# Strassen driver reworked into a pipelined pair schedule, with deferred low-half subtractions and key/value projection work moved inside it

A Trainium2 kernel in Tile, reviewed for correctness before it was run.

## The reference

~~~python
import jax, jax.numpy as jnp
from jax import lax
import numpy as np
D_MODEL = 1024
BATCH = 1
SEQ = 1024
DEPTH = 1
CHUNK = 64
MEM_LEN = 256
CONV_DIM = D_MODEL
CONV_WIDTH = 3
SB_HEADS = 16
SB_HEAD_DIM = 64
SB_DIM = SB_HEADS * SB_HEAD_DIM
SB_BLOCK = 128
X_HEADS = 4
X_HEAD_DIM = 256
X_DIM = X_HEADS * X_HEAD_DIM
N_BRANCH = 3
D_FF = 4 * D_MODEL
EPS = 1e-6
IN_SPLITS = [CONV_DIM, CONV_DIM, CONV_DIM, SB_DIM, SB_DIM, SB_DIM, X_DIM, N_BRANCH * D_MODEL]
IN_COLS = int(sum(IN_SPLITS))
kernel_name = "hybrid_conv_stickbreaking_memxattn_block"
def rms_norm(x, g):
    xf = x.astype(jnp.float32)
    y = xf * lax.rsqrt(jnp.mean(xf * xf, axis=-1, keepdims=True) + EPS)
    return (y * g.astype(jnp.float32)).astype(x.dtype)
def causal_depthwise_conv(u, w):
    c = u.shape[-1]
    return lax.conv_general_dilated(
        u, w.astype(u.dtype)[:, None, :], window_strides=(1,),
        padding=[(CONV_WIDTH - 1, 0)],
        dimension_numbers=("NWC", "WIO", "NWC"),
        feature_group_count=c)
def stick_breaking_attention(q, k, v):
    seq = q.shape[2]
    scale = q.shape[-1] ** -0.5
    outs = []
    for start in range(0, seq, SB_BLOCK):
        end = start + SB_BLOCK
        qb = q[:, :, start:end]
        kb = k[:, :, :end]
        vb = v[:, :, :end]
        z = jnp.einsum("bhqd,bhkd->bhqk", qb, kb).astype(jnp.float32) * scale
        t_idx = start + jnp.arange(SB_BLOCK)[:, None]
        s_idx = jnp.arange(end)[None, :]
        past = s_idx < t_idx
        log_beta = jax.nn.log_sigmoid(z)
        log_1mb = jnp.where(past, jax.nn.log_sigmoid(-z), 0.0)
        between = lax.cumsum(log_1mb, axis=3, reverse=True) - log_1mb
        a = jnp.where(past, jnp.exp(log_beta + between), 0.0)
        outs.append(jnp.einsum("bhqk,bhkd->bhqd", a.astype(vb.dtype), vb))
    return jnp.concatenate(outs, axis=2)
def memory_cross_attention(xq, mem_n, w_mem_kv, q_norm_g, k_norm_g):
    b, s, _ = xq.shape
    m = mem_n.shape[1]
    q = xq.reshape(b, s, X_HEADS, X_HEAD_DIM)
    kv = mem_n @ w_mem_kv
    k, v = jnp.split(kv, 2, axis=-1)
    k = k.reshape(b, m, X_HEADS, X_HEAD_DIM)
    v = v.reshape(b, m, X_HEADS, X_HEAD_DIM)
    q = rms_norm(q, q_norm_g)
    k = rms_norm(k, k_norm_g)
    scores = jnp.einsum("bqhd,bkhd->bhqk", q, k).astype(jnp.float32) * (X_HEAD_DIM ** -0.5)
    p = jax.nn.softmax(scores, axis=-1).astype(v.dtype)
    o = jnp.einsum("bhqk,bkhd->bqhd", p, v)
    return o.reshape(b, s, X_DIM)
def setup_inputs(seed: int = 0) -> dict:
    key = jax.random.key(seed)
    ks = jax.random.split(key, 20)
    f32 = jnp.float32
    def nrm(k, shape, fan_in):
        return jax.random.normal(k, shape, f32) * (fan_in ** -0.5)
    def gain(k, shape):
        return 1.0 + 0.02 * jax.random.normal(k, shape, f32)
    L = DEPTH
    return {
        "x": jax.random.normal(ks[0], (BATCH, SEQ, D_MODEL), f32),
        "mem": jax.random.normal(ks[1], (BATCH, MEM_LEN, D_MODEL), f32),
        "g_mix": gain(ks[2], (L, D_MODEL)),
        "g_mem": gain(ks[3], (L, D_MODEL)),
        "w_in": nrm(ks[4], (L, D_MODEL, IN_COLS), D_MODEL),
        "conv_w": nrm(ks[5], (L, CONV_WIDTH, CONV_DIM), CONV_WIDTH),
        "w_conv_out": nrm(ks[6], (L, CONV_DIM, D_MODEL), CONV_DIM),
        "w_sb_out": nrm(ks[7], (L, SB_DIM, D_MODEL), SB_DIM),
        "q_norm_g": gain(ks[8], (L, X_HEAD_DIM)),
        "k_norm_g": gain(ks[9], (L, X_HEAD_DIM)),
        "w_mem_kv": nrm(ks[10], (L, D_MODEL, 2 * X_DIM), D_MODEL),
        "w_x_out": nrm(ks[11], (L, X_DIM, D_MODEL), X_DIM),
        "w_out": nrm(ks[12], (L, D_MODEL, D_MODEL), D_MODEL),
        "g_mlp": gain(ks[13], (L, D_MODEL)),
        "w_up": nrm(ks[14], (L, D_MODEL, D_FF), D_MODEL),
        "w_down": nrm(ks[15], (L, D_FF, D_MODEL), D_FF),
    }
def reference(x, mem, g_mix, g_mem, w_in, conv_w, w_conv_out, w_sb_out, q_norm_g,
              k_norm_g, w_mem_kv, w_x_out, w_out, g_mlp, w_up, w_down):
    b, s, d = x.shape
    split_idx = list(np.cumsum(IN_SPLITS)[:-1])
    for l in range(DEPTH):
        h = rms_norm(x, g_mix[l])
        proj = h @ w_in[l]
        c_h, c_b, c_c, sq, sk, sv, xq, gate_pre = jnp.split(proj, split_idx, axis=-1)
        y_conv = (c_b * causal_depthwise_conv(c_c * c_h, conv_w[l])) @ w_conv_out[l]
        to_heads = lambda t: t.reshape(b, s, SB_HEADS, SB_HEAD_DIM).transpose(0, 2, 1, 3)
        o_sb = stick_breaking_attention(to_heads(sq), to_heads(sk), to_heads(sv))
        y_sb = o_sb.transpose(0, 2, 1, 3).reshape(b, s, SB_DIM) @ w_sb_out[l]
        mem_n = rms_norm(mem, g_mem[l])
        y_x = memory_cross_attention(xq, mem_n, w_mem_kv[l], q_norm_g[l], k_norm_g[l]) @ w_x_out[l]
        gates = jax.nn.sigmoid(gate_pre.astype(jnp.float32)).astype(x.dtype)
        gates = gates.reshape(b, s, N_BRANCH, d)
        merged = gates[:, :, 0] * y_conv + gates[:, :, 1] * y_sb + gates[:, :, 2] * y_x
        x = x + merged @ w_out[l]
        h2 = rms_norm(x, g_mlp[l])
        x = x + jnp.square(jax.nn.relu(h2 @ w_up[l])) @ w_down[l]
    return x
_drawn_inputs = setup_inputs
def setup_inputs(seed=0):
    import zlib
    import numpy as np
    out = dict(_drawn_inputs(seed))
    spreads = {}
    factors = {'g_mix': 2.896, 'g_mem': 8.0, 'q_norm_g': 8.0, 'k_norm_g': 8.0, 'g_mlp': 12.154}
    for name, (base, spread) in spreads.items():
        noise = np.random.default_rng([zlib.crc32(name.encode()), seed]).standard_normal(out[name].shape)
        drawn = base * np.exp(spread * noise) if base else spread * noise
        out[name] = __import__('jax').numpy.asarray(drawn.astype(out[name].dtype))
    for name, factor in factors.items():
        out[name] = (out[name] * factor).astype(out[name].dtype)
    return out
~~~

## The kernel before

This version passed the check below.

Parts that the change does not touch are left out, as marked.

~~~python
from contextlib import ExitStack
import numpy as np
import concourse.bass as bass
import concourse.tile as tile
from concourse import mybir
from concourse.masks import make_identity
from concourse._compat import with_exitstack
F32 = mybir.dt.float32
F32R = mybir.dt.float32r
AF = mybir.ActivationFunctionType
ALU = mybir.AluOpType
AX = mybir.AxisListType
P = 128
T = 1024
D = 1024
M = 256
KT = D // P
NPAIR = 8
NXH = 4
NM = M // P
FF = 4096
NQ = 4
EPS = 1e-6
C_CONV, C_GMIX, C_GMEM, C_GMLP, C_GQ, C_GK, C_N = 0, 24, 32, 40, 48, 50, 52
CT_H, CT_B, CT_C, CT_Q, CT_K, CT_XQ, CT_G = 0, 8, 16, 24, 32, 48, 56
N_PAGES = 40
# ... lines 27 to 29 left out
def block_kernel(ctx, tc, x, mem, small, w_in, w_v, w_kv, w_co, w_so, w_xo, w_out, w_up, w_dn, out):
    nc = tc.nc
    const = ctx.enter_context(tc.tile_pool(name="const", bufs=1))
    rawp = ctx.enter_context(tc.tile_pool(name="rawp", bufs=4))
    whlp = ctx.enter_context(tc.tile_pool(name="whlp", bufs=3))
    pgp = ctx.enter_context(tc.tile_pool(name="pgp", bufs=N_PAGES))
    stp = ctx.enter_context(tc.tile_pool(name="stp", bufs=8))
    hpp = ctx.enter_context(tc.tile_pool(name="hpp", bufs=3))
    ps_d = ctx.enter_context(tc.tile_pool(name="ps_d", bufs=3, space=bass.MemoryType.PSUM))
    ps_z = ctx.enter_context(tc.tile_pool(name="ps_z", bufs=2, space=bass.MemoryType.PSUM))
    ps_t = ctx.enter_context(tc.tile_pool(name="ps_t", bufs=2, space=bass.MemoryType.PSUM))
    ps_o = ctx.enter_context(tc.tile_pool(name="ps_o", bufs=1, space=bass.MemoryType.PSUM))
    dram = ctx.enter_context(tc.tile_pool(name="dram", bufs=1, space=bass.MemoryType.DRAM))
# ... lines 43 to 46 left out
    def page(dt=F32R, shape=(P, 1024)):
        return pgp.tile(list(shape), dt, tag="pg", name=nm("pg"))
    def stat(n):
        return stp.tile([P, n], F32, tag=f"st{n}", name=nm("st"))
    def pd():
        return ps_d.tile([P, 512], F32, tag="d", name=nm("d"))
    def pz():
        return ps_z.tile([P, 512], F32, tag="z", name=nm("z"))
    def pt():
        return ps_t.tile([P, 512], F32, tag="t", name=nm("t"))
    def po():
        return ps_o.tile([P, 512], F32, tag="o", name=nm("o"))
    def load(src):
        raw = rawp.tile([P, 1024], F32, tag="raw", name=nm("raw"))
        nc.sync.dma_start(out=raw, in_=src)
        return raw
    pin = [True]
    def split_w(raw, hl):
        a = nc.scalar.copy(hl[0], raw)
        b = nc.vector.tensor_tensor(out=hl[1], in0=raw, in1=f32v(hl[0]), op=ALU.subtract)
        if pin[0]:
            tc.keep_in_program_order(a)
            tc.keep_in_program_order(b)
    def halves(raw, paged=False):
        if paged:
            hl = (page(), page())
        else:
            w = whlp.tile([P, 2, 1024], F32R, tag="whl", name=nm("whl"))
            hl = (w[:, 0, :], w[:, 1, :])
        split_w(raw, hl)
        return hl
    def unit(src, paged=False):
        return halves(load(src), paged)
    def split(src, hi, lo, scale=None):
        if scale is None:
            nc.scalar.copy(hi, src)
            nc.vector.tensor_tensor(out=lo, in0=src, in1=f32v(hi), op=ALU.subtract)
        else:
            nc.scalar.activation(hi, src, AF.Copy, scale=scale)
            nc.vector.scalar_tensor_tensor(
                out=lo, in0=src, scalar=scale, in1=f32v(hi), op0=ALU.mult, op1=ALU.subtract
            )
    def mm3(ps, pairs):
        n = len(pairs)
        for i, ((ah, al), (bh, bl)) in enumerate(pairs):
            nc.tensor.matmul(ps, lhsT=ah, rhs=bh, start=i == 0, stop=False)
            nc.tensor.matmul(ps, lhsT=ah, rhs=bl, start=False, stop=False)
            nc.tensor.matmul(ps, lhsT=al, rhs=bh, start=False, stop=i == n - 1)
    def cut(hl, a, b):
        return (hl[0][:, a:b], hl[1][:, a:b])
    ident = const.tile([P, P], F32, name="ident")
    make_identity(nc, ident)
    sm = const.tile([P, C_N], F32, name="sm")
    nc.sync.dma_start(out=sm, in_=small)
    mhalf = const.tile([P, 8], F32, name="mhalf")
    nc.vector.memset(mhalf, -0.5)
    ones = const.tile([P, 1], F32, name="ones")
    nc.vector.memset(ones, 1.0)
    zero = const.tile([P, 1], F32, name="zero")
    nc.vector.memset(zero, 0.0)
    def rstd(ss, n, dim):
# ... lines 108 to 111 left out
        r = stat(n)
        nc.gpsimd.tensor_tensor(out=r, in0=a, in1=mhalf[:, 0:n], op=ALU.pow)
        return r
    def normed(src):
        ss = stat(1)
        xn = page(F32)
        nc.scalar.activation(xn, src, AF.Square, accum_out=ss)
        r = rstd(ss, 1, D)
        nc.vector.tensor_scalar_mul(xn, src, r)
        return xn
    def load_rows(src, r0, n):
        tiles = []
        for i in range(n):
            t = page(F32)
            nc.sync.dma_start(out=t, in_=src[r0 + i * P : r0 + (i + 1) * P, :])
            tiles.append(t)
        return tiles
    def norm_transpose(rows, dst, gcol):
        n = len(rows) * P
        for k in range(KT):
            tp = pt()
            for i, r in enumerate(rows):
                nc.tensor.transpose(tp[:, i * P : (i + 1) * P], r[:, k * P : (k + 1) * P], ident)
            hi, lo = dst(k)
            split(tp[:, 0:n], hi, lo, scale=sm[:, gcol + k : gcol + k + 1])
            yield
    def run(gen):
        for _ in gen:
            pass
    def chain(*gens):
        for g in gens:
            yield from g
    def fill(gen, n):
        for _ in range(n):
            next(gen, None)
    def weave(a, b, n=1):
        for _ in a:
            fill(b, n)
        run(b)
    def mm3_steps(ps, pairs, cuts=2):
        n = len(pairs)
        for i, ((ah, al), (bh, bl)) in enumerate(pairs):
            nc.tensor.matmul(ps, lhsT=ah, rhs=bh, start=i == 0, stop=False)
            nc.tensor.matmul(ps, lhsT=ah, rhs=bl, start=False, stop=False)
            nc.tensor.matmul(ps, lhsT=al, rhs=bh, start=False, stop=i == n - 1)
            if (i + 1) % (n // cuts) == 0:
                yield
    def project_steps(w, th, done, cuts=2):
        ps = pd()
        yield from mm3_steps(
            ps, [(cut(w, k * P, (k + 1) * P), hx(k, th)) for k in range(KT)], cuts
        )
        done(ps)
    def project(w, th):
        got = []
        for _ in project_steps(w, th, got.append):
            pass
        return got[0]
    order = tc.keep_in_program_order
    def vec(out, a, op, b):
        order(nc.vector.tensor_tensor(out=out, in0=a, in1=b, op=op))
    def act(out, in_, f=AF.Copy, **kw):
        order(nc.scalar.activation(out, in_, f, **kw))
    def flat(t):
        return t.rearrange("p a b -> p (a b)")
    def pair(dt=F32):
        return page(dt, (P, 2, 512))
    def split_o(src, hi, lo):
        act(hi, src)
        vec(lo, src, ALU.subtract, f32v(hi))
    def split_pair(t):
        hi, lo = pair(F32R), pair(F32R)
        split_o(flat(t), flat(hi), flat(lo))
        return [(hi[:, j, :], lo[:, j, :]) for j in range(2)]
    def whl_pair(src):
        w = whlp.tile([P, 2, 1024], F32R, tag="whl", name=nm("whl"))
        split_o(src, w[:, 0, :], w[:, 1, :])
        return [cut((w[:, 0, :], w[:, 1, :]), j * 512, j * 512 + 512) for j in range(2)]
    def chain_mm(ps, a, b, first=False, last=False):
        n = len(a)
        for i, ((ah, al), (bh, bl)) in enumerate(zip(a, b)):
            go = dict(skip_group_check=not first)
            m_ = nc.tensor.matmul(ps, lhsT=ah, rhs=bh, start=first and i == 0, stop=False, **go)
            if i == 0:
                order(m_)
            nc.tensor.matmul(ps, lhsT=ah, rhs=bl, start=False, stop=False, **go)
            nc.tensor.matmul(ps, lhsT=al, rhs=bh, start=False, stop=i == n - 1, **go)
    class Seconds:
        def __init__(self, gcol, keep=None):
            self.gcol, self.keep = gcol, keep
            self.h = {n: [None] * 4 for n in ("11", "21", "12", "22", "t1", "t2", "t3", "t4")}
            self.raw, self.new, self.p22 = [None] * 4, [None] * 4, None
        def tile(self, rows, k, dst):
            tp = pt()
            for i, r in enumerate(rows):
                nc.tensor.transpose(tp[:, i * P : (i + 1) * P], r[:, k * P : (k + 1) * P], ident)
            nc.scalar.activation(dst, tp, AF.Copy, scale=sm[:, self.gcol + k : self.gcol + k + 1])
        def first(self, rows):
            for kk in range(4):
                raw = self.raw[kk] = pair()
                for j in range(2):
                    self.tile(rows, kk + 4 * j, raw[:, j, :])
                    yield
                hi, lo = pair(F32R), pair(F32R)
                split(flat(raw), flat(hi), flat(lo))
                self.h["11"][kk], self.h["21"][kk] = ((hi[:, j, :], lo[:, j, :]) for j in range(2))
        def second_a(self, rows, kk):
            r0, r1, ta = self.raw[kk], pair(), pair()
            for j in range(2):
                self.tile(rows, kk + 4 * j, r1[:, j, :])
            if self.keep:
                nc.gpsimd.dma_start(out=self.keep[kk // 2][:, kk % 2, :], in_=r1[:, 0, :])
            vec(ta[:, 0, :], r1[:, 0, :], ALU.subtract, r0[:, 0, :])
            vec(ta[:, 1, :], r1[:, 1, :], ALU.subtract, ta[:, 0, :])
            self.h["t1"][kk], self.h["t2"][kk] = split_pair(ta)
            vec(r0[:, 0, :], r1[:, 1, :], ALU.subtract, r1[:, 0, :])
            vec(r0[:, 1, :], r0[:, 1, :], ALU.subtract, ta[:, 1, :])
            self.new[kk] = r1
        def second_b(self, kk):
            self.h["t3"][kk], self.h["t4"][kk] = split_pair(self.raw[kk])
            if kk % 2 == 0:
# ... lines 233 to 238 left out
    class Unit:
        def __init__(self, s1, s2, sec):
            self.s1_, self.s2_, self.h = s1, s2, sec.h
        def load(self):
            self.r1 = load(self.s1_)
            self.r2 = load(self.s2_)
        def w1(self):
            self.a11, self.a12 = whl_pair(self.r1)
        def w2(self):
            self.sa = pair()
            a21, a22 = self.r2[:, 0:512], self.r2[:, 512:1024]
            vec(self.sa[:, 1, :], a21, ALU.add, a22)
            vec(self.sa[:, 0, :], self.sa[:, 1, :], ALU.subtract, self.r1[:, 0:512])
            self.s2, self.s1 = whl_pair(flat(self.sa))
        def w3(self):
            sb = pair()
            vec(sb[:, 0, :], self.r1[:, 0:512], ALU.subtract, self.r2[:, 0:512])
            vec(sb[:, 1, :], self.r1[:, 512:1024], ALU.subtract, self.sa[:, 0, :])
            self.s3, self.s4 = whl_pair(flat(sb))
        def w4(self):
            w = pair(F32R)
            self.a22 = (w[:, 0, :], w[:, 1, :])
            split_o(self.r2[:, 512:1024], *self.a22)
        def half(self):
            return hpp.tile([P, 512], F32, tag="hp", name=nm("xh"))
        def p1(self):
            self.a, self.x0 = pd(), self.half()
            chain_mm(self.a, col4(self.a11), self.h["11"], first=True)
            act(self.x0, self.a)
        def p2(self):
            c = pz()
            chain_mm(c, col4(self.a12), self.h["21"], first=True, last=True)
            vec(self.dst(0, 0), c, ALU.add, self.x0)
            self.post(0, 0)
        def p6(self):
            chain_mm(self.a, col4(self.s2), self.h["t2"])
            self.xu = pair()
            act(self.xu[:, 0, :], self.a)
        def p5(self):
            self.c = pz()
            chain_mm(self.c, col4(self.s1), self.h["t1"], first=True)
            act(self.xu[:, 1, :], self.c)
        def p7(self):
            chain_mm(self.a, col4(self.s3), self.h["t3"])
            vec(self.dst(1, 1), self.a, ALU.add, self.xu[:, 1, :])
            self.post(1, 1)
        def p3(self):
            chain_mm(self.c, col4(self.s4), self.h["22"], last=True)
            vec(self.dst(0, 1), self.c, ALU.add, self.xu[:, 0, :])
            self.post(0, 1)
        def p4(self):
            chain_mm(self.a, col4(self.a22), self.h["t4"], last=True)
            self.direct(self.a)
        tiles = None
        def dst(self, i, j):
            if self.tiles is None:
                self.tiles = [None, None]
            if self.tiles[i] is None:
                self.tiles[i] = pair()
            return self.tiles[i][:, j, :]
        def post(self, i, j):
            pass
        def direct(self, a):
            act(self.dst(1, 0), a)
        def fin(self):
            pass
    def drive(U, extra):
        extra = iter(extra)
        def ex():
            next(extra, lambda: None)()
        NU = len(U)
        U[0].load()
        U[1].load()
        U[0].w1()
        U[1].w1()
        for u in range(2):
            ex()
            U[u].p1()
            ex()
            U[u].p2()
            U[u].w2()
        for u in range(2):
            ex()
            U[u].p6()
            ex()
            U[u].p5()
        for u in range(NU):
            un = U[u]
            nx = U[u + 1] if u + 1 < NU else None
            if u == 0:
                un.w3()
            if u < 2:
                un.w4()
            else:
                un.p1()
                U[u - 1].fin()
                un.w3()
                un.p2()
                un.w4()
            if u + 2 < NU:
                U[u + 2].load()
            if u >= 2:
                un.p6()
                un.p5()
            if u >= 1 and nx:
                nx.w1()
            un.p7()
            if u == 0:
                nx.w3()
            elif nx:
                nx.w2()
            un.p3()
            un.p4()
            if u == 0:
                un.fin()
        U[NU - 1].fin()
    q_scr = [[dram.tile([P, 1024], F32, name=f"qscr_{h}_{d2}") for d2 in range(2)] for h in range(NXH)]
    u_scr = [dram.tile([P, 1024], F32, name=f"uscr_{c}") for c in range(KT)]
    kv_scr = [[dram.tile([P, 1024], F32, name=f"kvscr_{n}_{i}") for i in range(NM)] for n in range(2)]
    h12_scr = [dram.tile([P, 2, 512], F32, name=f"h12scr_{i}") for i in range(2)]
    sec_h = Seconds(C_GMIX, h12_scr)
    def hx(k, th):
        return sec_h.h[("11", "12", "21", "22")[2 * (k // 4) + th]][k % 4]
    kv_w = {}
    def kv_load(cg):
        kv_w[cg] = [load(w_kv[cg, kp]) for kp in range(2)]
    def kv_split(cg):
        kv_w[cg] = [halves(r, kp == 1) for kp, r in enumerate(kv_w[cg])]
    def kv(cg):
        us = kv_w.pop(cg)
        to = kn if cg < 4 else vr
        for i in range(NM):
            ps = pd()[:, 0:256]
            yield from mm3_steps(
                ps,
                [
                    (cut(mem_t[k], i * P, (i + 1) * P), cut(us[k // 4], (k % 4) * 256, (k % 4) * 256 + 256))
# ... lines 376 to 378 left out
            )
            c0 = (cg % 4) * 256
            nc.scalar.copy(to[i][:, c0 : c0 + 256], ps)
    def k_norm(i):
# ... lines 383 to 392 left out
        for h in range(NXH):
            nc.vector.tensor_scalar_mul(
                kn[i][:, h * 256 : h * 256 + 256], kn[i][:, h * 256 : h * 256 + 256], r[:, h : h + 1]
            )
        nc.gpsimd.dma_start(out=kv_scr[0][i], in_=kn[i])
    mrows = load_rows(mem, 0, NM)
    kv_load(0)
    kv_load(1)
    xrows = load_rows(x, 0, 4)
    mts = [normed(t) for t in mrows]
    mnt = [(page(), page()) for _ in range(2)]
    mem_t = [cut(mnt[k // 4], (k % 4) * M, (k % 4 + 1) * M) for k in range(KT)]
    kv_split(0)
    run(norm_transpose(mts, lambda k: mem_t[k], C_GMEM))
    kv_split(1)
    kv_load(2)
    kn = [page(F32) for _ in range(NM)]
    run(kv(0))
    rows0 = [normed(t) for t in xrows]
    kv_load(3)
    run(kv(1))
    xrows = load_rows(x, 512, 4)
    kv_split(2)
    weave(sec_h.first(rows0), kv(2))
    kv_split(3)
    kv_load(4)
    rows1 = [normed(t) for t in xrows]
    run(kv(3))
    kv_load(5)
    for i in range(NM):
        k_norm(i)
    del kn
    vr = [page(F32) for _ in range(NM)]
    for kk in range(4):
        kv_split(4 + kk)
        steps = kv(4 + kk)
        fill(steps, 4)
        if kk + 6 < 8:
            kv_load(kk + 6)
        sec_h.second_a(rows1, kk)
        run(steps)
    for i in range(NM):
        nc.gpsimd.dma_start(out=kv_scr[1][i], in_=vr[i])
    pin[0] = False
    class QUnit(Unit):
        def __init__(self, h):
            super().__init__(w_in[CT_XQ + 2 * h], w_in[CT_XQ + 2 * h + 1], sec_h)
            self.to = q_scr[h]
        def fin(self):
            for i in range(2):
                nc.gpsimd.dma_start(out=self.to[i], in_=flat(self.tiles[i]))
    def tap(c, j):
        return sm[:, C_CONV + 3 * c + j : C_CONV + 3 * c + j + 1]
    def taps(c, prod, cv, act, stt):
        act(cv, prod, AF.Copy, scale=tap(c, 2))
        for j in (1, 2):
            stt(
                out=cv[:, j:1024],
                in0=prod[:, 0 : 1024 - j],
                scalar=tap(c, 2 - j),
                in1=cv[:, j:1024],
                op0=ALU.mult,
                op1=ALU.add,
            )
    class HUnit(Unit):
        def __init__(self, c):
            super().__init__(w_in[CT_H + c], w_in[CT_H + c + 1], sec_h)
    class CUnit(Unit):
        def __init__(self, c, hu):
            super().__init__(w_in[CT_C + c], w_in[CT_C + c + 1], sec_h)
            self.c0, self.hu = c, hu
        def fin(self):
            self.cv = []
            for i in range(2):
                prod = flat(self.tiles[i])
                vec(prod, prod, ALU.mult, flat(self.hu.tiles[i]))
                cv = flat(self.hu.tiles[i])
                taps(self.c0 + i, prod, cv, act, lambda **kw: order(nc.vector.scalar_tensor_tensor(**kw)))
                self.cv.append(cv)
            self.tiles = self.hu.tiles = None
    class BUnit(Unit):
        def __init__(self, c, cu):
            super().__init__(w_in[CT_B + c], w_in[CT_B + c + 1], sec_h)
            self.c0, self.cu = c, cu
        def fin(self):
            for i in range(2):
                b = flat(self.tiles[i])
                vec(b, b, ALU.mult, self.cu.cv[i])
                nc.gpsimd.dma_start(out=u_scr[self.c0 + i], in_=b)
            self.cu.cv = self.tiles = None
    units = [QUnit(h) for h in range(NXH)]
    for c in range(2, KT, 2):
        hu = HUnit(c)
        cu = CUnit(c, hu)
        units += [hu, cu, BUnit(c, cu)]
    drive(units, [lambda kk=kk: sec_h.second_b(kk) for kk in range(4)])
    h12 = [load(t.rearrange("p a b -> p (a b)")) for t in h12_scr]
    kn = [page(F32) for _ in range(NM)]
    for i in range(NM):
        nc.sync.dma_start(out=kn[i], in_=kv_scr[0][i])
    for kk in range(4):
        if kk % 2 == 0:
            p12 = pair(F32R), pair(F32R)
        j = kk % 2
        sec_h.h["12"][kk] = tuple(t_[:, j, :] for t_ in p12)
        split_o(h12[kk // 2][:, j * 512 : j * 512 + 512], *sec_h.h["12"][kk])
    o_scr = [
        [dram.tile([P, 1024], F32, name=f"oscr_{b}_{k}") for k in range(KT)] for b in range(2)
    ]
    g_scr = [
        [dram.tile([P, 1024], F32, name=f"gscr_{b}_{k}") for k in range(KT)] for b in range(3)
    ]
    v_scr = [dram.tile([P, 4, 1024], F32, name=f"vscr_{c}") for c in range(2)]
    kx_t = [(page(), page()) for _ in range(2)]
    def kx(h, d2):
        dt_ = 2 * h + d2
        return cut(kx_t[dt_ // 4], (dt_ % 4) * M, (dt_ % 4 + 1) * M)
    def k_transpose():
        for dp in range(4):
            tp = pt()
            for d2 in range(2):
                for i in range(NM):
                    nc.tensor.transpose(
                        tp[:, d2 * M + i * P : d2 * M + (i + 1) * P],
# ... lines 517 to 520 left out
            for d2 in range(2):
                hi, lo = kx(dp, d2)
                split(tp[:, d2 * M : d2 * M + M], hi, lo, scale=sm[:, C_GK + d2 : C_GK + d2 + 1])
            yield
    def xq_load(h):
        return {"raw": [load(q_scr[h][d2]) for d2 in range(2)]}
    def xq_split(st):
        st["q"] = [(page(), page()) for _ in range(2)]
        sq = [page(F32) for _ in range(2)]
        for d2 in range(2):
            raw = st["raw"][d2]
            nc.scalar.activation(sq[d2], raw, AF.Square)
            split(raw, *st["q"][d2], scale=sm[:, C_GQ + d2 : C_GQ + d2 + 1])
        nc.gpsimd.tensor_tensor(out=sq[0], in0=sq[0], in1=sq[1], op=ALU.add)
        st["sq"] = sq[0]
    def xq_scale(st):
# ... lines 537 to 577 left out
    def x_transpose(p):
        pT = (page(), page())
        for i in range(NM):
            tp = pt()
            for t4 in range(4):
# ... lines 583 to 585 left out
    def x_values(h, th, pT):
        for d2 in range(2):
            ps = pd()
            c0 = h * 256 + d2 * P
            mm3(ps, [(cut(vx[i], c0, c0 + P), cut(pT, i * 512, i * 512 + 512)) for i in range(NM)])
            ob = hpp.tile([P, 512], F32, tag="hp", name=nm("ox"))
            nc.scalar.copy(ob, ps)
            nc.gpsimd.dma_start(out=o_scr[1][2 * h + d2][:, th * 512 : th * 512 + 512], in_=ob)
    def v_steps():
        us = [unit(w_v[0, kp], True) for kp in range(4)]
        for cg in range(2):
            un = []
            for j in range(8):
                if cg == 0 and j >= 4:
                    un.append(unit(w_v[1, j - 4], True))
                ps = pd()
                yield from mm3_steps(
# ... lines 603 to 611 left out
                vv = hpp.tile([P, 512], F32, tag="hp", name=nm("vv"))
                nc.scalar.copy(vv, ps)
                nc.gpsimd.dma_start(
                    out=v_scr[cg][:, :, j * P : (j + 1) * P], in_=vv.rearrange("p (a e) -> p a e", a=4)
                )
            us = un
    A, B = slice(0, 64), slice(64, 128)
    def sb_qk(p, st):
        ka, kb, la, lb = page(), page(), page(), page()
        w = unit(w_in[CT_K + p])
        for th in range(2):
            s = slice(th * 512, th * 512 + 512)
            def done(ps):
                nc.scalar.copy(ka[A, s], ps[A])
                nc.scalar.copy(kb[B, s], ps[B])
                nc.vector.tensor_tensor(out=la[A, s], in0=ps[A], in1=f32v(ka[A, s]), op=ALU.subtract)
                nc.vector.tensor_tensor(out=lb[B, s], in0=ps[B], in1=f32v(kb[B, s]), op=ALU.subtract)
            yield from project_steps(w, th, done)
        for t_, to, from_ in ((ka, B, A), (kb, A, B), (la, B, A), (lb, A, B)):
# ... lines 631 to 633 left out
        for th in range(2):
            s = slice(th * 512, th * 512 + 512)
            def done(ps):
                nc.scalar.copy(qa[A, s], ps[A])
                nc.scalar.copy(qb[B, s], ps[B])
# ... lines 639 to 652 left out
    ROWS = ((A, B), (B, A))
    def sb_weights(st, hd, i):
        q, kh, kl = st["q"][hd], st["k"][hd], st["kl"][hd]
        W = (i + 1) * P
# ... lines 657 to 696 left out
    def sb_values(st, hd, g, aT):
# ... lines 698 to 710 left out
        tmp = hpp.tile([P, 512], F32, tag="hp", name=nm("tmp"))
# ... lines 712 to 727 left out
    def conv_steps(c):
# ... lines 729 to 745 left out
        for th in range(2):
            s = slice(th * 512, th * 512 + 512)
            def done(ps):
                nc.vector.tensor_tensor(out=cv[:, s], in0=ps, in1=cv[:, s], op=ALU.mult)
                if c == 0:
# ... lines 751 to 792 left out
    for p in range(NPAIR):
# ... lines 794 to 797 left out
        if p + 1 < NPAIR:
            gens.insert(2, sb_qk(p + 1, nxt))
            nfill += 8
        else:
            gens.append(conv_steps(0))
            nfill += 9
        more = chain(*gens)
        weight = [i + 4 for i in range(8)]
        total, seen, used = 2 * sum(weight), 0, 0
        for hd in range(2):
            aT = {}
            for i in range(8):
                be = sb_weights(st, hd, i)
                if hd == 0 and i == 0:
                    st["v"] = sb_v(p)
                def tail_t(st=st, hd=hd, i=i, be=be, aT=aT):
# ... lines 814 to 817 left out
                    sb_transpose(be, i, aT[i // 2])
                todo.append((step[0] + 2, tail_t))
                if i % 2:
                    todo.append((step[0] + 3, lambda st=st, hd=hd, g=i // 2, aT=aT: sb_values(st, hd, g, aT.pop(g))))
                seen += weight[i]
                goal = nfill * seen // total
                half = (goal - used + 1) // 2
                fill(more, half)
                todo.sort(key=lambda e: e[0])
                flush(0)
                fill(more, goal - used - half)
                used = goal
                step[0] += 1
                if p == NPAIR - 1 and hd == 1 and i in (3, 5, 6, 7):
                    u.append(unit(u_scr[1 + len(u)], True))
        if p + 1 < NPAIR:
            run(more)
    while todo:
        todo.pop(0)[1]()
        fill(more, 1)
    while len(u) < KT - 1:
        u.append(unit(u_scr[1 + len(u)], True))
    run(more)
    u = u0 + u
    m = []
# ... lines 843 to 845 left out
    for b, wsrc in ((0, w_co), (1, w_so), (2, w_xo)):
        ob, ob_next = ob_next, []
        for d in range(KT):
            if b < 2:
                ob_next.append(unit(o_scr[b][d], True))
            if b == 0:
                m.append(page(F32))
            if b == 2 and d >= 6:
                wo.append(unit(w_out[0, d - 6], True))
            g = load(g_scr[b][d])
            w = unit(wsrc[d])
            for th in range(2):
# ... lines 858 to 860 left out
                if b == 0:
                    nc.vector.tensor_tensor(out=m[d][:, s], in0=ps, in1=g[:, s], op=ALU.mult)
                else:
                    nc.vector.tensor_tensor(out=g[:, s], in0=ps, in1=g[:, s], op=ALU.mult)
                    nc.vector.tensor_tensor(out=m[d][:, s], in0=m[d][:, s], in1=g[:, s], op=ALU.add)
                if b == 2:
                    t_ = page(F32R, (P, 2, 512))
                    mT[d, th] = (t_[:, 0, :], t_[:, 1, :])
                    split(m[d][:, s], t_[:, 0, :], t_[:, 1, :])
    acc = [None] * 8
    rows = []
    sec_f = Seconds(C_GMLP)
    x_scr = [dram.tile([P, 1024], F32, name=f"xscr_{t}") for t in range(8)]
    f_scr = {
        (n, q): dram.tile([P, 4, 512], F32, name=f"fscr_{n}_{q}")
# ... lines 876 to 878 left out
    for ch in range(2):
        s = slice(ch * 512, ch * 512 + 512)
        while len(wo) < 4 * ch + 4:
            wo.append(unit(w_out[ch, len(wo) - 4 * ch], True))
        for t in range(8):
            th, i = t // 4, t % 4
# ... lines 885 to 887 left out
            ps = pd()
            steps = mm3_steps(
                ps,
                [
# ... lines 892 to 895 left out
            )
            if ch == 1 and t == 5:
                more = sec_f.first(rows[0:4])
            if ch == 1 and t >= 5:
                for _ in steps:
                    fill(more, 1)
            run(steps)
            nc.vector.tensor_tensor(out=acc[t][:, s], in0=ps, in1=acc[t][:, s], op=ALU.add)
            if ch == 1:
                rows.append(normed(acc[t]))
                nc.gpsimd.dma_start(out=x_scr[t], in_=acc[t])
    run(more)
    class FUnit(Unit):
        def __init__(self, u):
            super().__init__(w_up[u], w_up[16 + u], sec_f)
            self.u = u
        def post(self, i, j):
# ... lines 913 to 915 left out
        def direct(self, a):
            t_ = self.dst(1, 0)
            act(t_, a, AF.Relu)
            act(t_, t_, AF.Square)
        def fin(self):
            (fa, fb), fc = self.tiles, pair()
            self.put("11", fa[:, 0, :])
            self.put("22", fb[:, 1, :])
            vec(fc[:, 0, :], fa[:, 1, :], ALU.add, fb[:, 1, :])
            vec(fc[:, 1, :], fc[:, 0, :], ALU.subtract, fa[:, 0, :])
            self.put("s1", fc[:, 0, :])
            self.put("s2", fc[:, 1, :])
            vec(fa[:, 1, :], fa[:, 0, :], ALU.subtract, fa[:, 1, :])
            self.put("s3", fa[:, 1, :])
            self.put("12", fb[:, 0, :])
            s4 = self.half()
            vec(s4, fb[:, 0, :], ALU.subtract, fc[:, 1, :])
            self.put("s4", s4)
        def put(self, n, t_):
            nc.gpsimd.dma_start(out=f_scr[n, self.u // 4][:, self.u % 4, :], in_=t_)
    late = rows[4:8]
    drive(
        [FUnit(u) for u in range(16)],
        [lambda kk=kk: sec_f.second_a(late, kk) for kk in range(4)]
        + [lambda kk=kk: sec_f.second_b(kk) for kk in range(4)],
    )
    NAMES = ("11", "s1", "s2", "s4", "s3", "12", "22")
    TO = ((0, 0), (4, 1), (0, 1), (0, 1), (4, 1), (0, 0), (4, 0))
    PARTS = 7 * NQ
    blk, raws, fst, sec, tt = {}, {}, {}, {}, {}
    def block(q, kh, dh):
        got = []
        for kp in range(2):
            t_ = pair()
            nc.sync.dma_start(out=flat(t_), in_=w_dn[kh, dh, q, kp])
            got.append(t_)
        blk[q, kh, dh] = got
    def fetch(n):
        q, j = divmod(n, 7)
        if j == 0:
            block(q, 0, 0)
        raws[n] = [
            load(f_scr[NAMES[j], q][:, 2 * kp : 2 * kp + 2, :].rearrange("p a b -> p (a b)")) for kp in range(2)
        ]
        if j == 1:
            block(q, 0, 1)
        if j == 2:
            block(q, 1, 1)
        if j == 5:
            block(q, 1, 0)
    def prep(n, kp):
        q, j = divmod(n, 7)
        b = {c: blk[q, c // 10 - 1, c % 10 - 1][kp] for c in (11, 12, 21, 22) if (q, c // 10 - 1, c % 10 - 1) in blk}
        if j == 1:
            tt[q, kp] = pair()
        t_ = tt.get((q, kp))
        if j == 1:
            vec(flat(t_), flat(b[12]), ALU.subtract, flat(b[11]))
        elif j == 2:
            vec(flat(t_), flat(b[22]), ALU.subtract, flat(t_))
        elif j == 4:
            vec(flat(b[12]), flat(b[22]), ALU.subtract, flat(b[12]))
        elif j == 6:
            vec(flat(t_), flat(b[21]), ALU.subtract, flat(t_))
        src = {0: b.get(11), 1: t_, 2: t_, 3: b.get(22), 4: b.get(12), 5: b.get(21), 6: t_}[j]
        sec.setdefault(n, []).extend(split_pair(src))
        fst.setdefault(n, []).extend(whl_pair(raws[n][kp]) if kp == 0 else split_pair(raws[n][kp].rearrange("p (a b) -> p a b", a=2)))
    fetch(0)
    fetch(1)
    prep(0, 0)
    prep(0, 1)
    for t in range(8):
        acc[t] = page(F32)
        nc.gpsimd.dma_start(out=acc[t], in_=x_scr[t])
    for n in range(PARTS):
        q, j = divmod(n, 7)
        if n + 2 < PARTS:
            fetch(n + 2)
        if j == 0:
            banks_a = [pd(), pd(), pd(), po()]
        if j in (1, 5):
            banks_c = [pz(), pz(), pt(), pt()]
        banks = banks_a if j in (0, 2, 4, 6) else banks_c
        t0, dh = TO[j]
        s = slice(dh * 512, dh * 512 + 512)
        for i in range(4):
            chain_mm(
                banks[i],
                [cut(hl, i * P, i * P + P) for hl in fst[n]],
                sec[n],
                first=j in (0, 1, 5),
                last=j in (3, 5, 6),
            )
            if n + 1 < PARTS and i % 2 == 0:
                prep(n + 1, i // 2)
            vec(acc[t0 + i][:, s], banks[i], ALU.add, acc[t0 + i][:, s])
            if q == NQ - 1 and j >= 3:
                nc.sync.dma_start(out=out[(t0 + i) * P : (t0 + i + 1) * P, s], in_=acc[t0 + i][:, s])
def _layout(i):
    def cols(w):
        return w.reshape(8, P, -1, P).transpose(2, 1, 0, 3).reshape(-1, P, 1024)
    def rows(w, cg, n=2):
        return w.reshape(8 // n, n, P, cg, 1024 // n).transpose(3, 0, 2, 1, 4).reshape(cg, 8 // n, P, 1024)
    def per_part(v):
        return v.reshape(-1, P).T
# ... lines 1021 to 1042 left out
def kernel(**inputs):
    import concourse.bacc as _bacc
    from concourse.bass_utils import run_bass_kernel_spmd as _run
    nc = _bacc.Bacc("TRN2", target_bir_lowering=False, num_devices=1)
    arrays, args = {}, []
    for name, v in _layout(inputs).items():
        v = np.ascontiguousarray(v)
        arrays[f"in_{name}"] = v
        args.append(
            nc.dram_tensor(f"in_{name}", v.shape, mybir.dt.from_np(v.dtype), kind="ExternalInput").ap()
        )
    args.append(nc.dram_tensor("out_0", (T, D), F32, kind="ExternalOutput").ap())
# ... lines 1055 to 1059 left out
~~~

## The change

The change keeps the tensor engine busier around the Strassen-style projections. `split_o` now issues only the high-half copy at once and leaves the low-half subtraction to a later `settle()`, so the vector engine does not wait on each scalar copy. `drive` becomes a flat list of product pairs whose operands are prepared two pairs ahead. It starts the first product pair of four units early, so the second-half transposes and the last key/value projections can run in hooks between products. The down-projection's first operands are prepared during the last up-projection pair.

~~~diff
--- before.py
+++ after.py
@@ -175,11 +175,17 @@
     def flat(t):
         return t.rearrange("p a b -> p (a b)")
     def pair(dt=F32):
         return page(dt, (P, 2, 512))
+    owed = []
+    def settle():
+        while owed:
+            lo, src, hi = owed.pop(0)
+            vec(lo, src, ALU.subtract, f32v(hi))
     def split_o(src, hi, lo):
         act(hi, src)
-        vec(lo, src, ALU.subtract, f32v(hi))
+        settle()
+        owed.append((lo, src, hi))
     def split_pair(t):
         hi, lo = pair(F32R), pair(F32R)
         split_o(flat(t), flat(hi), flat(lo))
         return [(hi[:, j, :], lo[:, j, :]) for j in range(2)]
@@ -188,8 +194,9 @@
         split_o(src, w[:, 0, :], w[:, 1, :])
         return [cut((w[:, 0, :], w[:, 1, :]), j * 512, j * 512 + 512) for j in range(2)]
     def chain_mm(ps, a, b, first=False, last=False):
         n = len(a)
+        settle()
         for i, ((ah, al), (bh, bl)) in enumerate(zip(a, b)):
             go = dict(skip_group_check=not first)
             m_ = nc.tensor.matmul(ps, lhsT=ah, rhs=bh, start=first and i == 0, stop=False, **go)
             if i == 0:
@@ -301,58 +308,53 @@
         def direct(self, a):
             act(self.dst(1, 0), a)
         def fin(self):
             pass
-    def drive(U, extra):
-        extra = iter(extra)
-        def ex():
-            next(extra, lambda: None)()
+    def drive(U, hooks, late=None):
         NU = len(U)
-        U[0].load()
-        U[1].load()
-        U[0].w1()
-        U[1].w1()
-        for u in range(2):
-            ex()
-            U[u].p1()
-            ex()
-            U[u].p2()
-            U[u].w2()
-        for u in range(2):
-            ex()
-            U[u].p6()
-            ex()
-            U[u].p5()
-        for u in range(NU):
+        pairs = [(1, u) for u in range(4)] + [(2, 0), (2, 1), (3, 0), (3, 1)]
+        for u in range(2, NU):
+            pairs += [(k, u) for k in ((1, 2, 3) if u >= 4 else (2, 3))]
+        def prep(n):
+            if n < len(pairs):
+                k, u = pairs[n]
+                getattr(U[u], f"w{k}")()
+        def hook(n, i):
+            hooks.get((n, i), lambda: None)()
+        for u in range(4):
+            U[u].r1 = load(U[u].s1_)
+        for n in range(2):
+            prep(n)
+        done = None
+        for n, (k, u) in enumerate(pairs):
             un = U[u]
-            nx = U[u + 1] if u + 1 < NU else None
-            if u == 0:
-                un.w3()
-            if u < 2:
-                un.w4()
-            else:
-                un.p1()
-                U[u - 1].fin()
-                un.w3()
-                un.p2()
-                un.w4()
-            if u + 2 < NU:
-                U[u + 2].load()
-            if u >= 2:
-                un.p6()
-                un.p5()
-            if u >= 1 and nx:
-                nx.w1()
-            un.p7()
-            if u == 0:
-                nx.w3()
-            elif nx:
-                nx.w2()
-            un.p3()
-            un.p4()
-            if u == 0:
-                un.fin()
-        U[NU - 1].fin()
+            first, second = ((un.p1, un.p2), (un.p6, un.p5), (un.p7, un.p3))[k - 1]
+            final = n == len(pairs) - 1
+            if final and late:
+                late(0)
+            first()
+            prep(n + 2)
+            if n in (0, 1):
+                U[n].r2 = load(U[n].s2_)
+            if n + 1 < len(pairs) and pairs[n + 1][0] == 3:
+                v = pairs[n + 1][1]
+                U[v].w4()
+                if v + 2 < NU:
+                    U[v + 2].load()
+            hook(n, 0)
+            if final and late:
+                late(1)
+            second()
+            if done:
+                done.fin()
+                done = None
+            hook(n, 1)
+            if k == 3:
+                if final and late:
+                    late(2)
+                un.p4()
+                done = un
+        done.fin()
     q_scr = [[dram.tile([P, 1024], F32, name=f"qscr_{h}_{d2}") for d2 in range(2)] for h in range(NXH)]
     u_scr = [dram.tile([P, 1024], F32, name=f"uscr_{c}") for c in range(KT)]
     kv_scr = [[dram.tile([P, 1024], F32, name=f"kvscr_{n}_{i}") for i in range(NM)] for n in range(2)]
     h12_scr = [dram.tile([P, 2, 512], F32, name=f"h12scr_{i}") for i in range(2)]
@@ -422,19 +424,19 @@
     for i in range(NM):
         k_norm(i)
     del kn
     vr = [page(F32) for _ in range(NM)]
-    for kk in range(4):
-        kv_split(4 + kk)
-        steps = kv(4 + kk)
-        fill(steps, 4)
-        if kk + 6 < 8:
-            kv_load(kk + 6)
-        sec_h.second_a(rows1, kk)
-        run(steps)
-    for i in range(NM):
-        nc.gpsimd.dma_start(out=kv_scr[1][i], in_=vr[i])
-    pin[0] = False
+    kv_split(4)
+    run(kv(4))
+    def kv_late(cg):
+        kv_split(cg)
+        if cg + 1 < 8:
+            kv_load(cg + 1)
+        run(kv(cg))
+        if cg == 7:
+            for i in range(NM):
+                nc.gpsimd.dma_start(out=kv_scr[1][i], in_=vr[i])
+            pin[0] = False
     class QUnit(Unit):
         def __init__(self, h):
             super().__init__(w_in[CT_XQ + 2 * h], w_in[CT_XQ + 2 * h + 1], sec_h)
             self.to = q_scr[h]
@@ -484,9 +486,19 @@
     for c in range(2, KT, 2):
         hu = HUnit(c)
         cu = CUnit(c, hu)
         units += [hu, cu, BUnit(c, cu)]
-    drive(units, [lambda kk=kk: sec_h.second_b(kk) for kk in range(4)])
+    def a_(kk, cg=None):
+        def go():
+            sec_h.second_a(rows1, kk)
+            if cg:
+                kv_late(cg)
+        return go
+    def b_(sec, kk):
+        return lambda: sec.second_b(kk)
+    hooks = {(0, 1): a_(0, 5), (1, 0): a_(1), (1, 1): a_(2, 6), (2, 0): a_(3, 7)}
+    hooks.update({(4 + kk // 2, kk % 2): b_(sec_h, kk) for kk in range(4)})
+    drive(units, hooks)
     h12 = [load(t.rearrange("p a b -> p (a b)")) for t in h12_scr]
     kn = [page(F32) for _ in range(NM)]
     for i in range(NM):
         nc.sync.dma_start(out=kn[i], in_=kv_scr[0][i])
@@ -933,13 +945,12 @@
             self.put("s4", s4)
         def put(self, n, t_):
             nc.gpsimd.dma_start(out=f_scr[n, self.u // 4][:, self.u % 4, :], in_=t_)
     late = rows[4:8]
-    drive(
-        [FUnit(u) for u in range(16)],
-        [lambda kk=kk: sec_f.second_a(late, kk) for kk in range(4)]
-        + [lambda kk=kk: sec_f.second_b(kk) for kk in range(4)],
-    )
+    hooks = {
+        at: lambda kk=kk: sec_f.second_a(late, kk) for kk, at in enumerate(((0, 1), (1, 0), (1, 1), (2, 0)))
+    }
+    hooks.update({(4 + kk // 2, kk % 2): b_(sec_f, kk) for kk in range(4)})
     NAMES = ("11", "s1", "s2", "s4", "s3", "12", "22")
     TO = ((0, 0), (4, 1), (0, 1), (0, 1), (4, 1), (0, 0), (4, 0))
     PARTS = 7 * NQ
     blk, raws, fst, sec, tt = {}, {}, {}, {}, {}
@@ -968,8 +979,9 @@
         b = {c: blk[q, c // 10 - 1, c % 10 - 1][kp] for c in (11, 12, 21, 22) if (q, c // 10 - 1, c % 10 - 1) in blk}
         if j == 1:
             tt[q, kp] = pair()
         t_ = tt.get((q, kp))
+        settle()
         if j == 1:
             vec(flat(t_), flat(b[12]), ALU.subtract, flat(b[11]))
         elif j == 2:
             vec(flat(t_), flat(b[22]), ALU.subtract, flat(t_))
@@ -979,12 +991,15 @@
             vec(flat(t_), flat(b[21]), ALU.subtract, flat(t_))
         src = {0: b.get(11), 1: t_, 2: t_, 3: b.get(22), 4: b.get(12), 5: b.get(21), 6: t_}[j]
         sec.setdefault(n, []).extend(split_pair(src))
         fst.setdefault(n, []).extend(whl_pair(raws[n][kp]) if kp == 0 else split_pair(raws[n][kp].rearrange("p (a b) -> p a b", a=2)))
-    fetch(0)
-    fetch(1)
-    prep(0, 0)
-    prep(0, 1)
+    def ahead(i):
+        if i == 0:
+            fetch(0)
+            fetch(1)
+        else:
+            prep(0, i - 1)
+    drive([FUnit(u) for u in range(16)], hooks, ahead)
     for t in range(8):
         acc[t] = page(F32)
         nc.gpsimd.dma_start(out=acc[t], in_=x_scr[t])
     for n in range(PARTS):
~~~

## The check

The check is the build for the chip, then a run in the instruction-level simulator with its race detector on. The run must end, and the outputs must be finite and agree with the reference within bounds. The ways it can end:

A. it passes
B. a data race: two accesses to the same memory (SBUF, PSUM or DRAM) that nothing orders, a PSUM bank conflict among them
C. a semaphore race: a wait that different increments can meet, or an increment or clear that is not ordered with a wait and can change what the wait sees
D. deadlock or hang: instructions wait on each other for ever, whether the build finds the cycle, the simulator stops, or the run times out
E. NaN or inf turns up in an output or on the way
F. wrong values: finite, but they differ from the reference by more than the check allows
G. a read of memory that was never written or still holds another tile's data, or an access out of bounds
H. the build refuses the kernel: no space, an operand or instruction that the hardware rules do not allow, or a check of the builder such as low-precision accumulation
I. the chip stops the program with an error

## The review, before the run

**Raw slots at the start of the first `drive` (least trusted).** `rawp` has `bufs=4`.
- `kv_load(5)` takes two slots. They are read only by `kv_split(5)`, which now sits in `kv_late(5)` at hook `(0, 1)`.
- `U[u].r1 = load(U[u].s1_)` for four units then asks for four more.
- `U[0].r1` and `U[1].r1` stay live until `w3`, since `w2` and `w3` read `self.r1`. kv5 (2) + U0 (1) + U1 (1) = 4, so U2's `r1` has no slot.
- At n=0, `prep(n + 2)` runs `U[2].w1()` before `hook(n, 1)`. Its `act(hi, src)` is pinned by `order` and needs U2's `r1`.
- The slots can only come from kv5's splits. `nc.scalar.copy(hl[0], raw)` is also pinned, because `pin[0]` stays True until `kv_late(7)`, and it comes later on the same engine.
- The cycle: U2's copy waits for its load, the load waits for kv5's release, and kv5's copy waits behind U2's copy.

The up-projection `drive` has no kv loads. There U2 and U3 drop their first `r1` after `w1` (`U[v + 2].load()` reloads it), so four raw slots suffice.

**PSUM tag "d".** `ps_d` has `bufs=3`. With 2 + 2 + 1 in the other pools, all eight banks given on the Trainium skill's PSUM page are used.
- `p1` does `self.a, self.x0 = pd(), self.half()`. `p6`, `p7` and `p4` all accumulate into that bank, so it is freed only after `direct` in `p4`.
- `pairs` opens with `[(1, u) for u in range(4)]`. U0, U1 and U2 hold all three banks after n=2. U3's `p1` at n=3 needs a fourth, while U0's `p4` comes at n=6.
- `chain_mm` pins each chain's first matmul, so U0's `p6` cannot pass U3's `p1`. This is a second cycle, and the up-projection `drive` repeats it.
- `kv(7)` at hook `(2, 0)` also calls `pd()` while all three banks are held.
- The old driver held at most two such banks.

**Deferred low half.** `chain_mm` calls `settle()` first, so its operands are complete. The down-projection's `prep` settles before its in-place subtractions.
- The loop that builds `h["12"]` leaves its kk=3 low half in `owed`. The following projections use `mm3_steps`, which does not settle, yet `hx(3, 1)` reads that half.
- No visible line pays the debt before the up-projection. Those bytes of the `p12` page would be read unwritten in the simulator.
- The late subtraction also keeps two pages and one raw slot alive. The merge phase already needs 16 + 16 + 8 = 40 of 40 pages.
- This comes after the slot cycles, which are found at build time.

**Checked and found safe.**
- `ps_z`: the `p5` bank lives until `p3`. At most two are live, and `(3, 0)` precedes `(2, 2)`.
- `hpp`: `x0` lives only from `p1` to `p2`.
- `whlp` in the up-projection: U0's first pair is released after `p2`, before the fourth request.
- Order of products: `t1`/`t2` are built by hook `(2, 0)`, before `(2, 0)` in `pairs` at n=4. `t3`, `t4` and `22` are built in hooks at n=4 and 5, before n=6.
- Sources of owed subtractions (`ta`, `sa`, `sb`, `r2`): no visible line overwrites them before settlement. Their tiles stay held until the subtraction runs.
- kv keys: 5 is loaded before `drive`, and 6 and 7 are loaded one call ahead. No key is missing.
- `done.fin()` runs after the next pair's products, while `tiles` is still bound.
- Numerics: the accumulation flags and operand pairs in `p1` to `p7` are unchanged.

If the pins were weak enough for later work to overtake, the unpaid low half would remain and fail as an unwritten read.

Chances: A 2%, B 1%, C 0.5%, D 90%, E 0.5%, F 0.5%, G 4%, H 1%, I 0.5%.

Forecast: D.

## The result

The version deadlocked.

~~~text
DeadlockException: Deadlock detected!
Tile t_163_843 (needed by I-844, InstMatmult from kernel.py::214) is waiting for a slot of tag 't' of pool 'ps_t' (bufs=2); all of that tag's slots are held by t_146_738, t_147_744.
Tile raw_134_691 (needed by I-692, InstDMACopy from kernel.py::61) is waiting for a slot of tag 'raw' of pool 'rawp' (bufs=4); all of that tag's slots are held by raw_115_592, raw_116_594, raw_132_687, raw_133_689.
If the tiles on a line above must be live at the same time, raise bufs= for their tag or give some of them another tag.
  line 1070, in kernel: with tile.TileContext(nc) as tc:
~~~

## The repair

A later version passed the same check. Against the failing version:

~~~diff
--- before.py
+++ after.py
@@ -260,22 +260,23 @@
         def w3(self):
             sb = pair()
             vec(sb[:, 0, :], self.r1[:, 0:512], ALU.subtract, self.r2[:, 0:512])
             vec(sb[:, 1, :], self.r1[:, 512:1024], ALU.subtract, self.sa[:, 0, :])
             self.s3, self.s4 = whl_pair(flat(sb))
         def w4(self):
             w = pair(F32R)
             self.a22 = (w[:, 0, :], w[:, 1, :])
             split_o(self.r2[:, 512:1024], *self.a22)
+        bank = staticmethod(pd)
         def half(self):
             return hpp.tile([P, 512], F32, tag="hp", name=nm("xh"))
         def p1(self):
-            self.a, self.x0 = pd(), self.half()
+            self.a, self.x0 = self.bank(), self.half()
             chain_mm(self.a, col4(self.a11), self.h["11"], first=True)
             act(self.x0, self.a)
         def p2(self):
             c = pz()
             chain_mm(c, col4(self.a12), self.h["21"], first=True, last=True)
             vec(self.dst(0, 0), c, ALU.add, self.x0)
             self.post(0, 0)
         def p6(self):
             chain_mm(self.a, col4(self.s2), self.h["t2"])
@@ -318,35 +319,39 @@
             if n < len(pairs):
                 k, u = pairs[n]
                 getattr(U[u], f"w{k}")()
         def hook(n, i):
             hooks.get((n, i), lambda: None)()
         for u in range(4):
             U[u].r1 = load(U[u].s1_)
         for n in range(2):
             prep(n)
+        hook(-1, 0)
+        U[3].bank = po
         done = None
         for n, (k, u) in enumerate(pairs):
             un = U[u]
             first, second = ((un.p1, un.p2), (un.p6, un.p5), (un.p7, un.p3))[k - 1]
             final = n == len(pairs) - 1
             if final and late:
                 late(0)
             first()
             prep(n + 2)
-            if n in (0, 1):
-                U[n].r2 = load(U[n].s2_)
+            if n == 1:
+                U[0].load()
             if n + 1 < len(pairs) and pairs[n + 1][0] == 3:
                 v = pairs[n + 1][1]
                 U[v].w4()
                 if v + 2 < NU:
                     U[v + 2].load()
             hook(n, 0)
+            if n == 2:
+                U[1].load()
             if final and late:
                 late(1)
             second()
             if done:
                 done.fin()
                 done = None
             hook(n, 1)
             if k == 3:
                 if final and late:
@@ -364,19 +369,19 @@
     kv_w = {}
     def kv_load(cg):
         kv_w[cg] = [load(w_kv[cg, kp]) for kp in range(2)]
     def kv_split(cg):
         kv_w[cg] = [halves(r, kp == 1) for kp, r in enumerate(kv_w[cg])]
     def kv(cg):
         us = kv_w.pop(cg)
         to = kn if cg < 4 else vr
         for i in range(NM):
-            ps = pd()[:, 0:256]
+            ps = pz()[:, 0:256]
             yield from mm3_steps(
                 ps,
                 [
                     (cut(mem_t[k], i * P, (i + 1) * P), cut(us[k // 4], (k % 4) * 256, (k % 4) * 256 + 256))
                     for k in range(KT)
                 ],
                 4,
             )
             c0 = (cg % 4) * 256
@@ -414,19 +419,18 @@
     kv_load(3)
     run(kv(1))
     xrows = load_rows(x, 512, 4)
     kv_split(2)
     weave(sec_h.first(rows0), kv(2))
     kv_split(3)
     kv_load(4)
     rows1 = [normed(t) for t in xrows]
     run(kv(3))
-    kv_load(5)
     for i in range(NM):
         k_norm(i)
     del kn
     vr = [page(F32) for _ in range(NM)]
     kv_split(4)
     run(kv(4))
     def kv_late(cg):
         kv_split(cg)
         if cg + 1 < 8:
@@ -489,31 +493,32 @@
         units += [hu, cu, BUnit(c, cu)]
     def a_(kk, cg=None):
         def go():
             sec_h.second_a(rows1, kk)
             if cg:
                 kv_late(cg)
         return go
     def b_(sec, kk):
         return lambda: sec.second_b(kk)
-    hooks = {(0, 1): a_(0, 5), (1, 0): a_(1), (1, 1): a_(2, 6), (2, 0): a_(3, 7)}
+    hooks = {(-1, 0): lambda: kv_load(5), (0, 1): a_(0, 5), (1, 0): a_(1), (1, 1): a_(2, 6), (2, 0): a_(3), (2, 1): lambda: kv_late(7)}
     hooks.update({(4 + kk // 2, kk % 2): b_(sec_h, kk) for kk in range(4)})
     drive(units, hooks)
     h12 = [load(t.rearrange("p a b -> p (a b)")) for t in h12_scr]
     kn = [page(F32) for _ in range(NM)]
     for i in range(NM):
         nc.sync.dma_start(out=kn[i], in_=kv_scr[0][i])
     for kk in range(4):
         if kk % 2 == 0:
             p12 = pair(F32R), pair(F32R)
         j = kk % 2
         sec_h.h["12"][kk] = tuple(t_[:, j, :] for t_ in p12)
         split_o(h12[kk // 2][:, j * 512 : j * 512 + 512], *sec_h.h["12"][kk])
+    settle()
     o_scr = [
         [dram.tile([P, 1024], F32, name=f"oscr_{b}_{k}") for k in range(KT)] for b in range(2)
     ]
     g_scr = [
         [dram.tile([P, 1024], F32, name=f"gscr_{b}_{k}") for k in range(KT)] for b in range(3)
     ]
     v_scr = [dram.tile([P, 4, 1024], F32, name=f"vscr_{c}") for c in range(2)]
     kx_t = [(page(), page()) for _ in range(2)]
     def kx(h, d2):
~~~

## Which parts matter

Each of these was run through the same check:

- only the part of the repair at lines 269 to 269 (from `def half(self):`) of the failing version: deadlocked, as before
- only the part of the repair at lines 344 to 373 (from `if final and late:`) of the failing version: deadlocked ("DeadlockException: Deadlock detected! / Tile raw_197_1070 (needed by I-1071, InstDMACopy from kernel.py::61) is waiting for a slot of tag 'raw' of pool 'rawp' (bufs=4); all of that tag's slots are held by raw_132_687, raw_141_718, raw_178_909, raw_179_911. / Tile whl_192_1009 (needed by I-1010, InstTensorCopy from kernel.py::65) is waiting for a slot of tag 'whl' of pool 'whlp' (bufs=3); all of that tag's slots are held by whl_140_716, whl_159_837, whl_185_984.")
- only the part of the repair at lines 498 to 511 (from `hooks = {(0, 1): a_(0, 5), (1, 0): a_(1), (1, 1): a_(2, 6), (2, 0): a_`) of the failing version: deadlocked, as before
- the repair without its part at lines 336 to 337 (from `if n in (0, 1):`) of the failing version: passed the check
- the repair without its part at lines 423 to 423 (from `kv_load(5)`) of the failing version: passed the check

## Why

**The fault.** The `raw` tag has four slots (`bufs=4`). In code order, `kv_load(5)` takes two of them. Then `for u in range(4): U[u].r1 = load(U[u].s1_)` asks for four more.

Counting tiles from that loop, raw_132, raw_133, raw_134 and raw_135 are the `r1` of U0 to U3. The message's holders are therefore `kv_load(5)`'s pair (raw_115, raw_116) and the `r1` of U0 and U1. The waiter, raw_134_691, is U2's `r1`.

- raw_132 and raw_133 stay live until `w2` and `w3`. These are prepared much later, because the first four pairs are all `(1, u)`.
- raw_115 and raw_116 are freed only by `kv_split(5)` at hook `(0, 1)`. Its copies are pinned.
- `prep(2)` at n=0 comes earlier in the code. It runs `U[2].w1()`, whose pinned `act(hi, src)` reads raw_134.

So U2's load waits for kv5's split, and that split stands behind U2's copy.

**The `ps_t` line follows from this.** Counting on, 136 and 137 are `whl`, then come 138 `d`, 139 `xh`, 140 `whl`, 141 U0's `r2`, 142 `z` and 143 U0's output page. Next come 144 and 145 (`r1`, `ta`), then 146 and 147, the two transposes of `second_a(rows1, 0)`. Tile 163 is the first transpose of `second_a(rows1, 1)` at hook `(1, 0)`, later in the code.

U0's `p2` begins with `settle()`, whose subtraction needs U2's stuck copy, so page 143 is never written. Page 144 has the same tag and cannot be written before it. The activations that would drain t_146 and t_147 therefore cannot run. This is inferred from the code, but the `ps_t` line also vanishes in the 344–373 run.

**What removes it.** By its line numbers, the part at 344 to 373 is `if n == 2: U[1].load()` plus `pz()` in `kv`. With it alone, raw_134 no longer waits. U1's first `r1` is now read only by `w1`, so its slot returns early. The slot arithmetic credits the reload, though no run separates it from `pz()`.

That run then shows a second cycle. Counting on, whl_192 belongs to `kv_split(7)` at hook `(2, 0)`. The holders whl_140, whl_159 and whl_185 come earlier: U2's `w1`, U3's `w1` and U0's `w2`. The first of them comes free only after U2's `p2`, which the code places behind that hook and pins. raw_197 (U1's reload) waits partly on raw_178 and raw_179, the kv7 loads that this same split would release. Moving `kv_late(7)` to `(2, 1)`, after `second()`, answers this. The hook part (498–511, which also holds the added `settle()`) alone deadlocked as before, since it leaves the first cycle in place.

These are cures. They change order and lifetime, and raise no `bufs`.

**Not needed.**
- The part at 336 to 337 (`U[0].load()` at n=1): the repair passed without it.
- Deleting the early `kv_load(5)` at 423: passed without it. `hook(-1, 0)` still reloads kv5, so the earlier pair is never read and holds its slots only for its loads.
- The part at 269 is only `bank = staticmethod(pd)`: it changes nothing alone, but the repair's `self.bank()` in `p1` needs it.

**Not settled.** By arithmetic, U3's `p1` needs a fourth `d` bank while U0 to U2 hold three. `self.bank()` with `U[3].bank = po` answers that, and `pz()` removes `kv(7)`'s demand on the same tag. No message names tag `d`, and neither change was isolated. `settle()` after the `h12` loop pays a low half that `hx(3, 1)` reads. Leaving only it out was not run, and it has no part in this deadlock.

## On a chip

The build stopped with a `DeadlockException` while assigning slots, so no program was produced and nothing reached a chip. The cycle lies in slot lifetimes and pinned order, so the kernel could not be built as written. This rests on the tool message and the code.

## The review in hindsight

The review was right in letter and cause. The deciding step was counting the four `raw` slots at the opening of the first `drive`: "kv5 (2) + U0 (1) + U1 (1) = 4, so U2's `r1` has no slot". It then placed U2's pinned copy ahead of kv5's pinned split. The message lists exactly those holders and that waiter.

One check stopped short. "`whlp` in the up-projection: U0's first pair is released after `p2`, before the fourth request" covers only the second `drive`, which has no kv splits. In the first, `kv_split(7)` at hook `(2, 0)` asks for a `whl` slot while U2's `w1`, U3's `w1` and U0's `w2` hold all three, before U2's `p2`. Walking the tag through the hooks with `bufs=3` would have shown it. The 344–373 run reported it.

The review did not foresee the `ps_t` line, which the count above infers to be a consequence of the `raw` cycle. Its "d" cycle and its unpaid low half are matched by lines of the repair, but no run shows either one.

## What to carry to other kernels

When a change starts several units early or moves work into hooks, recount every tag of every pool at each step, with loads issued before the loop included. Then check whether the instruction that frees a slot stands, in pinned code order, behind the one that waits for it. Repeat the count for each call of a shared driver, because the hooks differ. Clearing one cycle may only uncover the next, as the `whl` wait did here, and reloading a tile later can free its slot without raising `bufs=`.
